# Order of the two sample-batch halves in the cross-attention value and transpose steps, across the bank plan, PE, ACT and DVE

A Trainium2 kernel in raw Bass, reviewed for correctness before it was run.

## The reference

~~~python
import jax
import jax.numpy as jnp
from jax import lax
import numpy as np
D_MODEL = 1024
BATCH = 1
SEQ = 512
DEPTH = 1
DEC_BATCH = 8
DEC_SEQ = 1
PAST_LEN = 1024
PAGE_SIZE = 128
MIX_WIDTH = D_MODEL
RWKV_WIDTH = MIX_WIDTH // 2
RWKV_HEAD = 64
RWKV_HEADS = RWKV_WIDTH // RWKV_HEAD
W_LORA = 64
A_LORA = 64
G_LORA = 128
RWKV_COLS = 3 * RWKV_WIDTH + W_LORA + A_LORA + G_LORA
SWA_WIDTH = MIX_WIDTH - RWKV_WIDTH
SWA_HEAD = 64
SWA_HEADS = SWA_WIDTH // SWA_HEAD
SWA_KV_HEADS = 2
KV_WIDTH = SWA_KV_HEADS * SWA_HEAD
SWA_COLS = SWA_WIDTH + 2 * KV_WIDTH
IN_COLS = RWKV_COLS + SWA_COLS
WINDOW = 128
BLOCK = 128
ROPE_THETA = 10000.0
MEM_TOKENS = 256
X_HEADS = 4
X_HEAD = 128
X_WIDTH = X_HEADS * X_HEAD
N_GROUPS = 4
EXPERTS_PER_GROUP = 8
TOP_K = 2
EXPERT_HIDDEN = 128
NORM_EPS = 1e-5
GN_EPS = 64e-5
L2_EPS = 1e-12
kernel_name = 'hymba_rwkv7_swa_sink_hmoe_step'
F32 = jnp.float32
def rms_norm(x, gain):
    xf = x.astype(F32)
    y = xf * lax.rsqrt(jnp.mean(xf * xf, axis=-1, keepdims=True) + NORM_EPS)
    return (y * gain.astype(F32)).astype(x.dtype)
def rope(x, pos):
    dh = x.shape[-1]
    half = dh // 2
    inv_freq = ROPE_THETA ** (-jnp.arange(half, dtype=F32) * 2.0 / dh)
    ang = pos.astype(F32)[:, None] * inv_freq[None, :]
    cos = jnp.cos(ang)[None, :, None, :]
    sin = jnp.sin(ang)[None, :, None, :]
    xf = x.astype(F32)
    x1, x2 = xf[..., :half], xf[..., half:]
    return jnp.concatenate([x1 * cos - x2 * sin, x2 * cos + x1 * sin], axis=-1).astype(x.dtype)
def rwkv7_time_mix(p, shift_prev, wkv0, lp):
    B, T, _ = p.shape
    C = RWKV_WIDTH
    pf = p.astype(F32)
    prev = jnp.concatenate([shift_prev.astype(F32)[:, None, :], pf[:, :-1]], axis=1)
    xm = pf + (prev - pf) * lp['mu_shift'].astype(F32)
    r = xm[..., :C]
    k = xm[..., C:2 * C]
    v = xm[..., 2 * C:3 * C]
    o = 3 * C
    xw = xm[..., o:o + W_LORA]
    xa = xm[..., o + W_LORA:o + W_LORA + A_LORA]
    xg = xm[..., o + W_LORA + A_LORA:]
    w = -jax.nn.softplus(-(lp['w_decay0'].astype(F32) + jnp.tanh(xw) @ lp['w_decay_up'].astype(F32))) - 0.5
    decay = jnp.exp(-jnp.exp(w))
    a = jax.nn.sigmoid(lp['a0'].astype(F32) + xa @ lp['w_a_up'].astype(F32))
    g = jax.nn.sigmoid(xg) @ lp['w_g_up'].astype(F32)
    def heads(t):
        return t.reshape(B, T, RWKV_HEADS, RWKV_HEAD)
    kk = heads(k * lp['k_k'].astype(F32))
    kk = kk / jnp.maximum(jnp.sqrt(jnp.sum(kk * kk, axis=-1, keepdims=True)), L2_EPS)
    k = k * (1.0 + (a - 1.0) * lp['k_a'].astype(F32))
    rh, wh, kh, vh, ah = heads(r), heads(decay), heads(k), heads(v), heads(a)
    seq = (jnp.moveaxis(rh, 1, 0), jnp.moveaxis(wh, 1, 0), jnp.moveaxis(kh, 1, 0),
           jnp.moveaxis(vh, 1, 0), jnp.moveaxis(-kk, 1, 0), jnp.moveaxis(kk * ah, 1, 0))
    def step(S, inp):
        r_t, w_t, k_t, v_t, a_t, b_t = inp
        sa = jnp.einsum('bhij,bhj->bhi', S, a_t)
        S = S * w_t[:, :, None, :] + sa[..., None] * b_t[:, :, None, :] + v_t[..., None] * k_t[:, :, None, :]
        return S, jnp.einsum('bhij,bhj->bhi', S, r_t)
    S_final, y = lax.scan(step, wkv0.astype(F32), seq)
    y = jnp.moveaxis(y, 0, 1)
    mu = jnp.mean(y, axis=-1, keepdims=True)
    var = jnp.mean(jnp.square(y - mu), axis=-1, keepdims=True)
    yn = ((y - mu) * lax.rsqrt(var + GN_EPS)).reshape(B, T, C)
    yn = yn * lp['ln_x_w'].astype(F32) + lp['ln_x_b'].astype(F32)
    bonus = jnp.sum(rh * kh * lp['r_k'].astype(F32), axis=-1, keepdims=True) * vh
    out = (yn + bonus.reshape(B, T, C)) * g
    return out.astype(p.dtype), p[:, -1], S_final.astype(wkv0.dtype)
def sink_softmax(s, sink):
    hkv, gq = s.shape[-4], s.shape[-3]
    col = jnp.broadcast_to(sink.astype(F32).reshape(hkv, gq, 1, 1), s.shape[:-1] + (1,))
    return jax.nn.softmax(jnp.concatenate([s, col], axis=-1), axis=-1)[..., :-1]
def swa_banded(q, k, v, sink):
    B, T, Hq, Dh = q.shape
    Hkv = k.shape[2]
    G = Hq // Hkv
    NB = T // BLOCK
    qb = q.reshape(B, NB, BLOCK, Hkv, G, Dh).astype(F32)
    def band(t):
        tb = t.reshape(B, NB, BLOCK, Hkv, Dh)
        prev = jnp.concatenate([jnp.zeros_like(tb[:, :1]), tb[:, :-1]], axis=1)
        return jnp.concatenate([prev, tb], axis=2)
    kc, vc = band(k), band(v)
    s = jnp.einsum('bnqkgd,bnskd->bnkgqs', qb, kc.astype(F32)) * (Dh ** -0.5)
    i = jnp.arange(BLOCK)[:, None]
    j = jnp.arange(2 * BLOCK)[None, :]
    diff = i + BLOCK - j
    blk = jnp.arange(NB)[:, None, None]
    valid = (diff >= 0) & (diff < WINDOW) & ((blk > 0) | (j >= BLOCK))
    s = jnp.where(valid[None, :, None, None], s, -jnp.inf)
    pr = sink_softmax(s, sink)
    o = jnp.einsum('bnkgqs,bnskd->bnqkgd', pr.astype(v.dtype), vc)
    return o.reshape(B, T, Hq * Dh)
def swa_with_buffer(q, k, v, pos, k_past, v_past, sink):
    B, T, Hq, Dh = q.shape
    Hkv = k.shape[2]
    G = Hq // Hkv
    WB = k_past.shape[1]
    kc = jnp.concatenate([k_past.astype(k.dtype), k], axis=1)
    vc = jnp.concatenate([v_past.astype(v.dtype), v], axis=1)
    kpos = jnp.concatenate([pos[0] - WB + jnp.arange(WB, dtype=jnp.int32), pos])
    diff = pos[:, None] - kpos[None, :]
    valid = (diff >= 0) & (diff < WINDOW)
    qg = q.reshape(B, T, Hkv, G, Dh).astype(F32)
    s = jnp.einsum('btkgd,bskd->bkgts', qg, kc.astype(F32)) * (Dh ** -0.5)
    s = jnp.where(valid, s, -jnp.inf)
    pr = sink_softmax(s, sink)
    o = jnp.einsum('bkgts,bskd->btkgd', pr.astype(vc.dtype), vc)
    return o.reshape(B, T, Hq * Dh), kc[:, -WB:], vc[:, -WB:]
def hybrid_mixer(h, pos, shift_prev, wkv0, k_past, v_past, lp):
    B, T, _ = h.shape
    proj = h @ lp['w_in']
    p_rwkv = proj[..., :RWKV_COLS]
    p_swa = proj[..., RWKV_COLS:]
    y_rwkv, new_shift, new_wkv = rwkv7_time_mix(p_rwkv, shift_prev, wkv0, lp)
    q = rope(p_swa[..., :SWA_WIDTH].reshape(B, T, SWA_HEADS, SWA_HEAD), pos)
    k = rope(p_swa[..., SWA_WIDTH:SWA_WIDTH + KV_WIDTH].reshape(B, T, SWA_KV_HEADS, SWA_HEAD), pos)
    v = p_swa[..., SWA_WIDTH + KV_WIDTH:].reshape(B, T, SWA_KV_HEADS, SWA_HEAD)
    if k_past is None:
        y_swa = swa_banded(q, k, v, lp['attn_sink'])
        wb = min(WINDOW, T)
        new_k, new_v = k[:, T - wb:], v[:, T - wb:]
    else:
        y_swa, new_k, new_v = swa_with_buffer(q, k, v, pos, k_past, v_past, lp['attn_sink'])
    y = jnp.concatenate([y_rwkv, y_swa.astype(y_rwkv.dtype)], axis=-1) @ lp['w_out']
    return y, new_shift, new_wkv, new_k, new_v
def memory_kv(mem, lp):
    B, M, _ = mem.shape
    mn = rms_norm(mem, lp['norm_mem'])
    mk = (mn @ lp['w_ck']).reshape(B, M, X_HEADS, X_HEAD)
    mv = (mn @ lp['w_cv']).reshape(B, M, X_HEADS, X_HEAD)
    return mk, mv
def memory_cross_attention(h, mk, mv, lp):
    B, T, _ = h.shape
    q = (h @ lp['w_cq']).reshape(B, T, X_HEADS, X_HEAD)
    s = jnp.einsum('bthd,bshd->bhts', q.astype(F32), mk.astype(F32)) * (X_HEAD ** -0.5)
    pr = jax.nn.softmax(s, axis=-1)
    o = jnp.einsum('bhts,bshd->bthd', pr.astype(mv.dtype), mv).reshape(B, T, X_WIDTH)
    return o @ lp['w_co']
def hierarchical_moe(h, lp):
    B, T, D = h.shape
    hf = h.reshape(B * T, D)
    lg = (hf @ lp['w_group_router'] + lp['b_group_router']).astype(F32)
    pg = jax.nn.softmax(lg, axis=-1)
    gsel = jnp.argmax(lg, axis=-1)
    onehot_g = jax.nn.one_hot(gsel, N_GROUPS, dtype=F32)
    p_sel = jnp.sum(pg * onehot_g, axis=-1)
    le = (hf @ lp['w_expert_router'] + lp['b_expert_router']).astype(F32)
    le = le.reshape(-1, N_GROUPS, EXPERTS_PER_GROUP)
    le_sel = jnp.take_along_axis(le, gsel[:, None, None], axis=1)[:, 0]
    top_v, top_i = lax.top_k(le_sel, TOP_K)
    top_w = jax.nn.softmax(top_v, axis=-1)
    gate_e = jnp.sum(jax.nn.one_hot(top_i, EXPERTS_PER_GROUP, dtype=F32) * top_w[..., None], axis=1)
    gate = onehot_g[:, :, None] * (p_sel[:, None] * gate_e)[:, None, :]
    out = jnp.zeros((B * T, D), h.dtype)
    for gi in range(N_GROUPS):
        hg = jnp.einsum('nd,edf->nef', hf, lp['w_exp_gate'][gi])
        hu = jnp.einsum('nd,edf->nef', hf, lp['w_exp_up'][gi])
        act = jax.nn.silu(hg) * hu * gate[:, gi, :, None].astype(hf.dtype)
        out = out + jnp.einsum('nef,efd->nd', act, lp['w_exp_down'][gi])
    return out.reshape(B, T, D)
def decoder_layer(x, pos, shift_prev, wkv0, k_past, v_past, mem_k, mem_v, lp):
    y, new_shift, new_wkv, new_k, new_v = hybrid_mixer(rms_norm(x, lp['norm_mix']), pos, shift_prev, wkv0, k_past, v_past, lp)
    x = x + y
    x = x + memory_cross_attention(rms_norm(x, lp['norm_cross']), mem_k, mem_v, lp)
    x = x + hierarchical_moe(rms_norm(x, lp['norm_ffn']), lp)
    return x, new_shift, new_wkv, new_k, new_v
def setup_inputs(seed: int = 0) -> dict:
    key = jax.random.key(seed)
    ks = iter(jax.random.split(key, 64))
    L = DEPTH
    G, E, FH = N_GROUPS, EXPERTS_PER_GROUP, EXPERT_HIDDEN
    wb = min(WINDOW, PAST_LEN)
    def nrm(shape, scale=1.0):
        return jax.random.normal(next(ks), shape, F32) * scale
    def gain(shape):
        return 1.0 + 0.1 * jax.random.normal(next(ks), shape, F32)
    def unif(shape, lo, hi):
        return jax.random.uniform(next(ks), shape, F32, lo, hi)
    return {
        'x_prompt': nrm((BATCH, SEQ, D_MODEL)),
        'x_sample': nrm((DEC_BATCH, DEC_SEQ, D_MODEL)),
        'mem_prompt': nrm((BATCH, MEM_TOKENS, D_MODEL)),
        'state_rwkv_shift': nrm((L, DEC_BATCH, RWKV_COLS)),
        'state_rwkv_wkv': nrm((L, DEC_BATCH, RWKV_HEADS, RWKV_HEAD, RWKV_HEAD), 0.5),
        'cache_swa_k': nrm((L, DEC_BATCH, wb, SWA_KV_HEADS, SWA_HEAD)),
        'cache_swa_v': nrm((L, DEC_BATCH, wb, SWA_KV_HEADS, SWA_HEAD)),
        'cache_mem_k': nrm((L, DEC_BATCH, MEM_TOKENS, X_HEADS, X_HEAD)),
        'cache_mem_v': nrm((L, DEC_BATCH, MEM_TOKENS, X_HEADS, X_HEAD)),
        'norm_mix': gain((L, D_MODEL)),
        'w_in': nrm((L, D_MODEL, IN_COLS), D_MODEL ** -0.5),
        'mu_shift': unif((L, RWKV_COLS), 0.0, 1.0),
        'w_decay0': unif((L, RWKV_WIDTH), -6.0, -1.0),
        'w_decay_up': nrm((L, W_LORA, RWKV_WIDTH), 0.5 * W_LORA ** -0.5),
        'a0': nrm((L, RWKV_WIDTH), 0.1),
        'w_a_up': nrm((L, A_LORA, RWKV_WIDTH), A_LORA ** -0.5),
        'w_g_up': nrm((L, G_LORA, RWKV_WIDTH), G_LORA ** -0.5),
        'k_k': 0.85 + nrm((L, RWKV_WIDTH), 0.1),
        'k_a': gain((L, RWKV_WIDTH)),
        'r_k': nrm((L, RWKV_HEADS, RWKV_HEAD), 0.1),
        'ln_x_w': gain((L, RWKV_WIDTH)),
        'ln_x_b': nrm((L, RWKV_WIDTH), 0.01),
        'attn_sink': nrm((L, SWA_HEADS), 0.5),
        'w_out': nrm((L, MIX_WIDTH, D_MODEL), MIX_WIDTH ** -0.5),
        'norm_cross': gain((L, D_MODEL)),
        'norm_mem': gain((L, D_MODEL)),
        'w_cq': nrm((L, D_MODEL, X_WIDTH), D_MODEL ** -0.5),
        'w_ck': nrm((L, D_MODEL, X_WIDTH), D_MODEL ** -0.5),
        'w_cv': nrm((L, D_MODEL, X_WIDTH), D_MODEL ** -0.5),
        'w_co': nrm((L, X_WIDTH, D_MODEL), X_WIDTH ** -0.5),
        'norm_ffn': gain((L, D_MODEL)),
        'w_group_router': nrm((L, D_MODEL, G), D_MODEL ** -0.5),
        'b_group_router': nrm((L, G), 0.01),
        'w_expert_router': nrm((L, D_MODEL, G * E), D_MODEL ** -0.5),
        'b_expert_router': nrm((L, G * E), 0.01),
        'w_exp_gate': nrm((L, G, E, D_MODEL, FH), D_MODEL ** -0.5),
        'w_exp_up': nrm((L, G, E, D_MODEL, FH), D_MODEL ** -0.5),
        'w_exp_down': nrm((L, G, E, FH, D_MODEL), FH ** -0.5),
        'norm_final': gain((D_MODEL,)),
    }
def reference(x_prompt, x_sample, mem_prompt, state_rwkv_shift, state_rwkv_wkv, cache_swa_k, cache_swa_v,
              cache_mem_k, cache_mem_v, norm_mix, w_in, mu_shift, w_decay0, w_decay_up, a0, w_a_up, w_g_up,
              k_k, k_a, r_k, ln_x_w, ln_x_b, attn_sink, w_out, norm_cross, norm_mem, w_cq, w_ck, w_cv, w_co,
              norm_ffn, w_group_router, b_group_router, w_expert_router, b_expert_router, w_exp_gate,
              w_exp_up, w_exp_down, norm_final):
    bp = x_prompt.shape[0]
    pos_p = jnp.arange(x_prompt.shape[1], dtype=jnp.int32)
    pos_s = PAST_LEN + jnp.arange(x_sample.shape[1], dtype=jnp.int32)
    xp, xs = x_prompt, x_sample
    p_shift, p_wkv, p_k, p_v, p_mk, p_mv = [], [], [], [], [], []
    s_shift, s_wkv, s_k, s_v = [], [], [], []
    for l in range(DEPTH):
        lp = dict(norm_mix=norm_mix[l], w_in=w_in[l], mu_shift=mu_shift[l], w_decay0=w_decay0[l],
                  w_decay_up=w_decay_up[l], a0=a0[l], w_a_up=w_a_up[l], w_g_up=w_g_up[l], k_k=k_k[l],
                  k_a=k_a[l], r_k=r_k[l], ln_x_w=ln_x_w[l], ln_x_b=ln_x_b[l], attn_sink=attn_sink[l],
                  w_out=w_out[l], norm_cross=norm_cross[l], norm_mem=norm_mem[l], w_cq=w_cq[l], w_ck=w_ck[l],
                  w_cv=w_cv[l], w_co=w_co[l], norm_ffn=norm_ffn[l], w_group_router=w_group_router[l],
                  b_group_router=b_group_router[l], w_expert_router=w_expert_router[l],
                  b_expert_router=b_expert_router[l], w_exp_gate=w_exp_gate[l], w_exp_up=w_exp_up[l],
                  w_exp_down=w_exp_down[l])
        mk_p, mv_p = memory_kv(mem_prompt, lp)
        shift0 = jnp.zeros((bp, RWKV_COLS), xp.dtype)
        wkv_init = jnp.zeros((bp, RWKV_HEADS, RWKV_HEAD, RWKV_HEAD), state_rwkv_wkv.dtype)
        xp, sh, wk, kn, vn = decoder_layer(xp, pos_p, shift0, wkv_init, None, None, mk_p, mv_p, lp)
        p_shift.append(sh); p_wkv.append(wk); p_k.append(kn); p_v.append(vn); p_mk.append(mk_p); p_mv.append(mv_p)
        xs, sh, wk, kn, vn = decoder_layer(xs, pos_s, state_rwkv_shift[l], state_rwkv_wkv[l], cache_swa_k[l],
                                           cache_swa_v[l], cache_mem_k[l], cache_mem_v[l], lp)
        s_shift.append(sh); s_wkv.append(wk); s_k.append(kn); s_v.append(vn)
    y_prompt = rms_norm(xp, norm_final)
    y_sample = rms_norm(xs, norm_final)
    prompt_shift = jnp.stack(p_shift)
    prompt_wkv = jnp.stack(p_wkv)
    prompt_swa_k = jnp.stack(p_k)
    prompt_swa_v = jnp.stack(p_v)
    prompt_mem_k = jnp.stack(p_mk)
    prompt_mem_v = jnp.stack(p_mv)
    sample_shift = jnp.stack(s_shift)
    sample_wkv = jnp.stack(s_wkv)
    sample_swa_k = jnp.stack(s_k)
    sample_swa_v = jnp.stack(s_v)
    return (y_prompt, y_sample, prompt_shift, prompt_wkv, prompt_swa_k, prompt_swa_v, prompt_mem_k,
            prompt_mem_v, sample_shift, sample_wkv, sample_swa_k, sample_swa_v)
_drawn_inputs = setup_inputs
def setup_inputs(seed=0):
    import zlib
    import numpy as np
    out = dict(_drawn_inputs(seed))
    spreads = {}
    factors = {'ln_x_b': 3.876, 'attn_sink': 5.949, 'b_group_router': 32.1, 'b_expert_router': 3.473}
    for name, (base, spread) in spreads.items():
        noise = np.random.default_rng([zlib.crc32(name.encode()), seed]).standard_normal(out[name].shape)
        drawn = base * np.exp(spread * noise) if base else spread * noise
        out[name] = jnp.asarray(drawn.astype(out[name].dtype))
    for name, factor in factors.items():
        out[name] = (out[name] * factor).astype(out[name].dtype)
    return out
~~~

## The kernel before

This version passed the check below.

Parts that the change does not touch are left out, as marked.

~~~python
from contextlib import ExitStack
import numpy as np
import concourse.bass as bass
from concourse import mybir
F32 = mybir.dt.float32
I32 = mybir.dt.int32
U32 = mybir.dt.uint32
ALU = mybir.AluOpType
ACT = mybir.ActivationFunctionType
X = mybir.AxisListType.X
P = 128
D = 1024
KD = D // P
SEQ = 512
NS = 8
NT = SEQ + NS
HALF = NT // 2
TILES = SEQ // P
H = 8
HD = 64
PAIRS = H // 2
CH = 64
NCH = SEQ // CH
RW = 14
SW = 6
RCOLS = RW * P
MT = 256
XH = 4
EPS = 1e-5
GN_EPS = 64e-5
L2_EPS = 1e-12
KAPPA = float(np.exp(-0.5))
NEG = -1e30
NE = 32
FH = 128
PAIRS_E = 2 * NT
BS = 64
BSHIFT = BS.bit_length() - 1
OVER = (PAIRS_E - 1) // BS
NBLK = NE + OVER
COUNT = max(NBLK, BS)
MISC = COUNT + 16
BANKS = 8
PAR_ROWS = (("mu_shift", 14), ("w_decay0", 4), ("a0", 4), ("k_k", 4), ("k_a", 4), ("r_k", 4), ("ln_x_w", 4),
            ("ln_x_b", 4))
FRONT_ORDER = [("proj", 12), ("proj", 13), ("proj", 14), ("lora_in", 0), ("proj", 15), ("mT", 0), ("lora", 0), ("mem", 0),
# ... lines 47 to 50 left out
RECUR_ORDER = [("tok", 0, 0), ("AB", 0, 0), ("AB", 0, 1), ("N0", 0, 0), ("level", 0, 0), ("level", 0, 1),
# ... lines 52 to 65 left out
CROSS_ORDER = (("xs", 0), ("qrow", 0), ("xs", 1), ("qb", 0), ("xp", 0), ("qb", 1), ("xs", 2), ("qb", 2), ("xp", 1),
               ("qb", 3), ("qb", 4), ("xs", 3), ("xp", 2), ("qb", 5), ("qb", 6), ("xp", 3), ("qb", 7))
WC_ORDER = ("csT", 0, "cpT", 1, "co", 2, "coT", 3, 4)
# ... lines 69 to 78 left out
def bank_plan():
    g = [(("par",), "v"), (("shift_in",), "v")]
    for t in range(TILES + 1):
        g += [(("xT", t, i), "v") for i in range(2)]
    for what, n in FRONT_ORDER:
        if what == "proj":
            g += [(("proj", n, s), "a") for s in range(2)]
        elif what == "mT":
            g += [(("mT", t, i), "v") for t in range(2) for i in range(2)]
        elif what == "lora":
            g += [((key, c, s), "a") for key in ("lora_w", "lora_a") for c in range(4) for s in range(2)]
        elif what == "mem":
            g += [((key, t), "a") for key in ("mk", "mv", "mkT") for t in range(2)]
        elif what == "sums":
            g += [(("norm_k", n, s), "a") for s in range(2)] + [(("bonus", n, s), "v") for s in range(2)]
    g += [(("shift_out", i), "a") for i in range(4)]
    g += [(("svec", i), "a") for i in range(6)]
    g += [(("tokV", t), "a") for t in range(TILES)]
    for what, t, n in RECUR_ORDER:
        if what == "level":
            for q in range(2):
                if n > 0:
                    g += [(("XM", t, q, n), "v")]
                if n < 4:
                    g += [(("MM", t, q, n), "a")]
                if n < 5:
                    g += [(("NN", t, q, n), "v" if n % 2 else "a")]
        else:
            g += {"tok": [(("tok", t, i), "a") for i in range(3)],
                  "AB": [(("AB", t, h), "v") for h in range(4 * n, 4 * n + 4)],
                  "N0": [(("N0", t, q), "a") for q in range(2)],
                  "fin": [(("akv", t), "v"), (("G", t), "v"), (("WT", t), "a")],
                  "U": [(("U", t, n, 0), "v"), (("U", t, n, 1), "v")],
                  "S": [(("S", t, n), "v")],
                  "Y": [(("Y", t), "a")],
                  "sample": [],
                  "rq": [(("rq", t, n), "v")],
                  "rk": [(("rka", t, n), "v"), (("rkb", t, n), "v")],
                  "vk": [(("vtok",), "a"), (("kvout",), "a")],
                  "ws": [(("s", t, e, i), "v") for e in range(2) for i in range(2)],
                  "wp": [(("pT", t, i), "a") for i in range(4)] + [(("o", t), "a")]}[what]
    g += [(("wkvT",), "a"), (("ysT",), "v")]
    g += [(("mean", c, s), "v") for c in range(4) for s in range(2)]
    g += [(("gate", c, s), "a") for c in range(4) for s in range(2)]
    g += [(("qd", e), "v") for e in range(2)]
    g += [(("var", c, s), "a") for c in range(4) for s in range(2)]
    g += [(("kT", i), "a") for i in range(2)]
    g += [(("ss", e), "v") for e in range(2)]
    g += [(("ssT",), "v")]
    g += [(("spT",), "v"), (("so",), "v")]
    g += projected_rows("wo", "xT2")
    g += [(("q", h, s), "a") for h in range(XH) for s in range(2)]
    for step in CROSS_ORDER:
        what, n = step
        g += {"xs": [(("xs", n, i), "a") for i in range(2)],
              "xp": [(("xpT", n, i), "a") for i in range(2)] + [(("xo", n), "a")],
              "qrow": [(("qrow",), "a")],
              "qb": [(("qb", n), "v")]}[what]
    for step in WC_ORDER:
        if step in ("csT", "cpT"):
            g += [((step,), "v")]
        elif step == "co":
            g += [(("co", i), "a") for i in (1, 0)]
        elif step == "coT":
            g += [(("coT", i), "v") for i in (1, 0)]
        else:
            g += [(("wc", step, n), "v") for n in range(2)]
            if step >= 1:
                g += [(("xT3", step - 1, i), "v") for i in range(2)]
    g += [(("xT3", TILES, i), "v") for i in range(2)]
    g += [(("route", t), "v") for t in range(TILES + 1)]
    g += [(("ranks",), "v"), (("slots",), "v")]
    return g
def small_kernel(nc, A, O):
    plan = bank_plan()
    place = {key: n for n, (key, _) in enumerate(plan)}
    rank, count = {}, {"v": 0, "a": 0}
    for key, e in plan:
        count[e] += 1
        rank[key] = (e, count[e])
    with ExitStack() as ctx:
        def sem(name):
            return ctx.enter_context(nc.semaphore(name))
        arena = ctx.enter_context(nc.sbuf_tensor("arena", [P, 53166], F32))
        at = {}
        def region(name, words, start=None):
            if start is None:
                start = at["_end"]
                at["_end"] = start + words
            at[name] = start
            return arena[:, start:start + words]
        at["_end"] = 0
        ident = region("ident", P)
        bones = region("bones", P)
        maskAB = region("maskAB", 4 * P).rearrange("p (a t) -> p a t", a=4)
        swamask = region("swamask", 2 * P)
        tri = region("tri", P)
        sel = region("sel", 5 * P).rearrange("p (a t) -> p a t", a=5)
        cosT = region("cosT", NT)
        sinT = region("sinT", NT)
        misc = region("misc", MISC)
        gains = region("gains", 4 * KD).rearrange("p (a k) -> p a k", a=4)
        par = region("par", 48)
        small = region("small", 64)
        lora = region("lora", 512)
        gup = region("gup", 512)
        mkT = region("mkT", XH * MT).rearrange("p (h s) -> p h s", h=XH)
        mv = region("mv", 2 * 512).rearrange("p (t n) -> p t n", t=2)
        stat = region("stat", 64)
        stats = [stat[:, 32 * i:32 * i + 32] for i in range(2)]
        sinks = region("sinks", 2 * H)
        saved = region("saved", RW * 9).rearrange("p (j n) -> p j n", j=RW)
        shiftS = region("shiftS", RW * NS).rearrange("p (j n) -> p j n", j=RW)
        PC = region("PC", 32).rearrange("p (c n) -> p c n", c=4)
        wS = region("wS", 32).rearrange("p (c n) -> p c n", c=4)
        hA = region("hA", KD * NT).rearrange("p (k n) -> p k n", k=KD)
        hB = region("hB", KD * NT).rearrange("p (k n) -> p k n", k=KD)
        ring = [region(f"ring{i}", 4096) for i in range(3)]
        PR = region("PR", RW * (NT + 1)).rearrange("p (j n) -> p j n", j=RW)
        SQ = region("SQ", SW * NT).rearrange("p (j n) -> p j n", j=SW)
        B0 = region("B0", 4 * NT).rearrange("p (c n) -> p c n", c=4)
        B1 = region("B1", 4 * NT).rearrange("p (c n) -> p c n", c=4)
        xreg = region("x", 5 * D)
        x = xreg.rearrange("p (t n) -> p t n", t=5)
        tokV = region("tokV", TILES * 512).rearrange("p (t n) -> p t n", t=TILES)
        STr = region("ST", 9 * 256)
        ST = STr.rearrange("p (s c i) -> p s c i", s=9, c=4)
# ... lines 206 to 230 left out
        WT = ring[2][:, 2560:3072].rearrange("p (c t) -> p c t", c=4)
        Ut = ring[2][:, 3072:3584]
        yT = hB
        SS = arena[:, at["hB"] + 2080:at["hB"] + 2080 + 2048].rearrange("p (i j) -> p i j", i=32)
# ... lines 235 to 243 left out
        RK = [hA.rearrange("p k n -> p (k n)")[:, i * NT:(i + 1) * NT] for i in range(2)]
# ... lines 245 to 259 left out
        QD = STr[:, 1024:1088].rearrange("p (b c e) -> p b c e", b=NS, c=4)
# ... lines 261 to 281 left out
        NW = len(wslots)
# ... lines 283 to 308 left out
        RC = route_region(6 * NE)
# ... lines 310 to 312 left out
        J = 2 * T5
# ... lines 314 to 333 left out
        banks = [ctx.enter_context(nc.psum_tensor(f"bank{i}", [P, 512], F32)) for i in range(BANKS)]
        vec_d = nc.dram_tensor("vec_d", (6, NS, 512), F32, kind="Internal").ap()
        hn_d = nc.dram_tensor("hn_d", (NT, D), F32, kind="Internal").ap()
        pair_d = nc.dram_tensor("pair_d", (PAIRS_E, D), F32, kind="Internal").ap()
        ys_d = nc.dram_tensor("ys_d", (NS, 512), F32, kind="Internal").ap()
# ... lines 339 to 438 left out
        PARC = {}
# ... lines 440 to 471 left out
        def _(sp):
# ... lines 473 to 591 left out
            for t in range(T5):
                R = tile_rows(t)
# ... lines 594 to 624 left out
            for t in range(T5):
                R = tile_rows(t)
                sp.dma_start(ydt[t][0:R, :, :], prow_d[t * P:t * P + R]).then_inc(s_yl[t], 16)
            for t in range(T5):
                R = tile_rows(t)
# ... lines 630 to 724 left out
        def _(pe):
# ... lines 726 to 741 left out
            for t in range(TILES + 1):
                R = tile_rows(t)
# ... lines 744 to 970 left out
            def window_scores(t, _):
                k0 = max(t - 1, 0) * P
                W = (t + 1) * P - k0
# ... lines 974 to 1054 left out
            def output_share(t, n, chunks, start):
                R = tile_rows(t)
# ... lines 1057 to 1085 left out
            def rows_transposed(key, first, t):
                R = tile_rows(t)
# ... lines 1088 to 1098 left out
                    output_share(t, n, recurrence, False)
                    close()
                if t >= 1:
                    rows_transposed("xT2", 0, t - 1)
            rows_transposed("xT2", 0, TILES)
            weights_in(pe, ("w_cq",))
            done(pe, ("xT2", 4, 1))
            for h in range(XH):
                for s in range(2):
                    o = reuse(pe, ("q", h, s))
                    for k in range(KD):
                        mm(o[:, 0:HALF], weights(("w_cq",))[:, k, h * P:(h + 1) * P],
                           hA[:, k, s * HALF:(s + 1) * HALF], k == 0, k == KD - 1)
                    close()
            done(pe, ("q", 3, 1))
            def prompt_scores(t):
                for i in range(2):
                    o = reuse(pe, ("xs", t, i))
                    for n in range(2):
                        mm(o[:, n * MT:(n + 1) * MT], qT[:, 2 * i + n, t * P:(t + 1) * P], mkT[:, 2 * i + n, :])
                    close()
            def prompt_values(t):
                pe.wait_ge(s_prob, 6 + t)
                sm = Sm[(5 + t) % 2][:, 0:1024].rearrange("p (h s) -> p h s", h=XH)
                for i in range(2):
                    o = reuse(pe, ("xpT", t, i))
                    for n in range(2):
                        for a in range(2):
                            tr(o[:, (2 * n + a) * P:(2 * n + a + 1) * P], sm[:, 2 * i + n, a * P:(a + 1) * P])
                    close()
                done(pe, ("xpT", t, 1))
                o = reuse(pe, ("xo", t))
                for h in range(XH):
                    for a in range(2):
                        mm(o[:, h * P:(h + 1) * P], mv[:, a, h * P:(h + 1) * P], PTc[:, h, a, :], a == 0, a == 1)
                close()
            def sample_queries(_):
                o = reuse(pe, ("qrow",))
                for h in range(XH):
                    tr(o[0:NS, h * P:(h + 1) * P], qT[:, h, SEQ:NT])
                close()
            def query_everywhere(b):
                done(pe, ("qrow",))
                o = reuse(pe, ("qb", b))
                mm(o[:, :], ident[0:NS, b:b + 1].to_broadcast([NS, P]), qrow)
                close()
            for what, n in CROSS_ORDER:
                {"xs": prompt_scores, "xp": prompt_values, "qrow": sample_queries, "qb": query_everywhere}[what](n)
            def sample_scores_T():
                pe.wait_ge(s_ksum, NS)
                o = reuse(pe, ("csT",))
                for st in range(2):
                    tr(o[0:32, st * P:(st + 1) * P], csS[:, st, :])
                close()
            def sample_weights_T():
                pe.wait_ge(s_prob, 10)
                o = reuse(pe, ("cpT",))
                for st in range(2):
                    tr(o[:, st * 32:(st + 1) * 32], Sm[1][0:32, st * P:(st + 1) * P])
                close()
            def sample_values():
                done(pe, ("cpT",))
                for i in (1, 0):
                    for b in range(4 * i, 4 * i + 4):
                        pe.wait_ge(s_kvr[b], 32)
                    o = reuse(pe, ("co", i))
                    for st in range(2):
                        for j in range(4):
                            mm(o[32 * j:32 * j + 32, :], cpS[:, st, :], cache_of(4 * i + j)[:, st, :], st == 0, st == 1)
                    close()
            def sample_outputs_T():
                for i in (1, 0):
                    done(pe, ("co", i))
                    o = reuse(pe, ("coT", i))
                    for h in range(XH):
                        tr(o[:, h * P:(h + 1) * P], coS[i][:, h * P:(h + 1) * P])
                    close()
            def cross_output(t):
                R = tile_rows(t)
                if t == TILES:
                    done(pe, ("coT", 0))
                for n in range(2):
                    o = reuse(pe, ("wc", t, n))
                    for h in range(XH):
                        mm(o[0:R, :], yT[:, h, t * P:t * P + R], weights(("w_co",), 4)[:, h, n * 512:(n + 1) * 512],
                           h == 0, h == XH - 1)
                    close()
                if t >= 1:
                    rows_transposed("xT3", 5, t - 1)
            done(pe, ("xo", 3))
            weights_in(pe, ("w_co",))
            for step in WC_ORDER:
                if step == "csT":
                    sample_scores_T()
                elif step == "cpT":
                    sample_weights_T()
                elif step == "co":
                    sample_values()
                elif step == "coT":
                    sample_outputs_T()
                else:
                    cross_output(step)
            rows_transposed("xT3", 5, TILES)
            done(pe, ("xT3", 4, 1))
            pe.wait_ge(s_rw, 16 * 4)
            for t in range(T5):
                R = tile_rows(t)
                o = reuse(pe, ("route", t))
                for k in range(KD):
                    mm(o[0:R, 0:36], hA[:, k, t * P:t * P + R], wr[:, k, :], k == 0, k == KD - 1)
                close()
            pe.wait_ge(s_mk, 1)
            o = reuse(pe, ("ranks",))
            for t in range(T5):
                later = T5 - t
                mm(o[:, (t + 1) * NE:(T5 + 1) * NE].rearrange("p (u e) -> p u e", u=later), onesm,
                   Mk[:, t, :].unsqueeze(1).to_broadcast([P, later, NE]), t == 0, t == T5 - 1)
                mm(o[:, t * NE:(t + 1) * NE], tri, Mk[:, t, :], False, True)
            close()
            pe.wait_ge(s_slot, 1)
            o = reuse(pe, ("slots",))
            for j in range(J):
                mm(o[0:BS, 0:NBLK], in_row[:, j, :], in_block[:, j, :], j == 0, j == J - 1)
            close()
            done(pe, ("slots",))
            bX, bG, bA = banks[0], [banks[2], banks[6]], banks[3]
            bY = [banks[4], banks[5]]
            def rows_T(i, b, r):
                pe.wait_ge(s_gx[i % NB3], r * 32 + (i // NB3 * 16 + 16))
                if b is not None:
                    pe.wait_ge(s_vx, b)
                transposes(i % NB3).then_inc(s_pX, 1)
            def transposes(i):
                xk = xg[i].rearrange("p (q k) -> p k q", k=KD)
# ... lines 1233 to 1294 left out
        def _(act):
# ... lines 1296 to 1301 left out
            for t in range(TILES + 1):
                R = tile_rows(t)
# ... lines 1304 to 1416 left out
                    o = filled(act, ("Y", t))
                    if t == 0:
                        act.wait_ge(s_bv, 4)
                    act.copy(yT[:, 0:4, t * P:(t + 1) * P], o[:, :].rearrange("p (c t) -> p c t", c=4)) \
                        .then_inc(evac["a"], 1)
            o = filled(act, ("wkvT",))
            act.copy(wkvO, o[0:64, :]).then_inc(evac["a"], 1)
            act.wait_ge(s_kvw, 32)
            act.wait_ge(s_newkv, 32)
            for c in range(4):
                for s in range(2):
                    o = filled(act, ("gate", c, s))
                    act.copy(gateS[:, c, s * HALF:(s + 1) * HALF], o[:, 0:HALF]).then_inc(evac["a"], 1)
            for c in range(4):
                for s in range(2):
                    o = filled(act, ("var", c, s))
                    act.activation(ydev[:, c, s * HALF:(s + 1) * HALF], o[:, 0:HALF], ACT.Sqrt, scale=1.0 / HD,
                                   bias=small[:, 40:41]).then_inc(evac["a"], 1)
            for i in range(2):
                o = filled(act, ("kT", i))
                act.copy(kTs[:, 4 * i:4 * i + 4, :], o[:, :].rearrange("p (b s) -> p b s", b=4)) \
                    .then_inc(evac["a"], 1)
            exps(4, 64, 1, P, True)
            def row_norm(key, t):
                R = tile_rows(t)
                done(act, (key, t, 1))
                ms = small[0:R, t:t + 1]
                link(act.activation(junk[0:R, :], x[0:R, t, :], ACT.Square, accum_out=ms))
                act.activation(ms, ms, ACT.Sqrt, scale=1.0 / D, bias=small[0:R, 41:42]).then_inc(s_sq2, 1)
            for t in range(T5):
                row_norm("wo", t)
            for h in range(XH):
                for s in range(2):
                    o = filled(act, ("q", h, s))
                    act.copy(qT[:, h, s * HALF:(s + 1) * HALF], o[:, 0:HALF]).then_inc(evac["a"], 1)
            for what, n in CROSS_ORDER:
                if what == "xs":
                    act.wait_ge(s_max, 6 + n)
                    stat = stats[(5 + n) % 2]
                    sm = Sm[(5 + n) % 2][:, 0:1024].rearrange("p (h s) -> p h s", h=XH)
                    for i in range(2):
                        o = bank(("xs", n, i))
                        for h in (2 * i, 2 * i + 1):
                            ins = act.activation(sm[:, h, :], o[:, (h % 2) * MT:(h % 2 + 1) * MT], ACT.Exp,
                                                 scale=P ** -0.5, bias=stat[:, 8 + h:9 + h],
                                                 accum_out=stat[:, 16 + h:17 + h])
                        ins.then_inc(evac["a"], 1)
                elif what == "xp":
                    for i in range(2):
                        o = filled(act, ("xpT", n, i))
                        act.copy(PTc[:, 2 * i:2 * i + 2, :, :], o[:, :].rearrange("p (n a q) -> p n a q", n=2, a=2)) \
                            .then_inc(evac["a"], 1)
                    o = filled(act, ("xo", n))
                    act.copy(yT[:, 0:4, n * P:(n + 1) * P], o[:, :].rearrange("p (c q) -> p c q", c=4)) \
                        .then_inc(evac["a"], 1)
                elif what == "qrow":
                    o = filled(act, ("qrow",))
                    act.copy(qrow, o[0:NS, :]).then_inc(evac["a"], 1)
            for step in WC_ORDER:
                if step == "csT":
                    exps(9, 32, 1, MT, False)
                elif step == "co":
                    for i in (1, 0):
                        o = filled(act, ("co", i))
                        act.copy(coS[i], o[:, :]).then_inc(evac["a"], 1)
                elif step not in ("cpT", "coT"):
                    row_norm("wc", step)
            act.wait_ge(s_exp1, 1)
            act.activation(Ta[:, :, 0:4], Ta[:, :, 0:4], ACT.Exp).then_inc(s_exp2, 1)
            act.wait_ge(s_exp1, 2)
            act.activation(ee, ee, ACT.Exp).then_inc(s_exp2, 1)
            bG, bA, bY = [banks[2], banks[6]], banks[3], banks[5]
            def act_block(i, b, r, first=False):
                act.wait_ge(s_pG, b + 1)
                act.activation(silu, bG[i % 2][0:BS, 0:FH], ACT.Silu).then_inc(s_as, 1)
                act.wait_ge(s_pA, b + 1)
                act.copy(actT, bA[:, 0:BS]).then_inc(s_aa, 1)
                act.wait_ge(s_pY, b + 1)
                if not first:
                    act.wait_ge(s_ys[i], r * 16)
                act.copy(yb[i][:, 512:1024], bY[0:BS, :]).then_inc(s_ay, 1)
            for i in range(NB3):
                act_block(i, i, 0, True)
            with act.Fori(1, NE // NB3) as it:
                for i in range(NB3):
                    act_block(i, it * NB3 + i, it)
            beyond = act.value_load(eidI[0:1, OVER:OVER + 1], min_val=0, max_val=OVER)
            with act.If(beyond > 0):
                act.wait_ge(s_ys[0], 16 * (NE // NB3))
                with act.Fori(0, OVER) as n:
                    act.wait_ge(s_oP, n * 4 + 2)
                    act.activation(silu, bG[0][0:BS, 0:FH], ACT.Silu).then_inc(s_oA, 1)
                    act.wait_ge(s_oP, n * 4 + 3)
                    act.copy(actT, bA[:, 0:BS]).then_inc(s_oA, 1)
                    act.wait_ge(s_oP, n * 4 + 4)
                    act.copy(yb[0][:, 512:1024], bY[0:BS, :]).then_inc(s_oA, 1)
            with act.Else():
                act.wait_ge(s_pY, NE)
            for t in range(T5):
                R = tile_rows(t)
                act.wait_ge(s_comb, t + 1)
                ms = small[0:R, t:t + 1]
                link(act.activation(junk[0:R, :], x[0:R, t, :], ACT.Square, accum_out=ms))
                act.activation(ms, ms, ACT.Sqrt, scale=1.0 / D, bias=small[0:R, 41:42]).then_inc(s_sq3, 1)
        @block.vector
        def _(dve):
            chain = [0]
            def link(ins):
                chain[0] += 1
                ins.then_inc(v_ch, 1)
                dve.wait_ge(v_ch, chain[0])
            tt, ts, stt = dve.tensor_tensor, dve.tensor_scalar, dve.scalar_tensor_tensor
            link(dve.memset(PR[:, :, 0:1], 0.0))
            link(dve.memset(small[:, 40:41], GN_EPS))
            dve.memset(small[:, 41:42], EPS).then_inc(s_eps, 1)
            o = filled(dve, ("par",))
            dve.tensor_copy(par[:, 0:42], o[:, 0:42]).then_inc(evac["v"], 1)
            o = filled(dve, ("shift_in",))
            dve.tensor_copy(shiftS, o[:, 0:RW * NS].rearrange("p (j n) -> p j n", j=RW)).then_inc(evac["v"], 1)
            def first_rows(t):
                R = tile_rows(t) if t < 5 else P
                rows = x[0:R, t, :] if t < 5 else memX[:, t - 5, :]
                dve.wait_ge(s_sq, t + 1)
                ms = small[0:R, t:t + 1]
                link(dve.reciprocal(ms, ms))
                ts(rows, rows, ms, None, ALU.mult).then_inc(s_xn, 1)
            def first_gained(t):
                R = tile_rows(t)
# ... lines 1545 to 1577 left out
            def before_sums(c, mixed):
                dve.wait_ge(s_mix, mixed)
                R_, K_ = PR[:, c, 1:1 + NT], PR[:, 4 + c, 1:1 + NT]
# ... lines 1581 to 1590 left out
            def after_sums(c):
                R_, K_ = PR[:, c, 1:1 + NT], PR[:, 4 + c, 1:1 + NT]
# ... lines 1593 to 1628 left out
            for c in range(4):
                V_ = PR[:, 8 + c, 1:1 + NT]
# ... lines 1631 to 1654 left out
            def window_tile(t):
                W = P if t == 0 else 2 * P
# ... lines 1657 to 1785 left out
            o = filled(dve, ("so",))
            dve.tensor_copy(yT[:, 4:8, SEQ:NT], o[:, 0:32].rearrange("p (c b) -> p c b", c=4)) \
                .then_inc(evac["v"], 1)
            def residual(key, first, gi, hkey, t):
                R = tile_rows(t)
                if key == "wo":
                    dve.wait_ge(s_xr[t], 16)
                for n in range(2):
                    o = filled(dve, (key, t, n))
                    ns = slice(n * 512, (n + 1) * 512)
                    tt(x[0:R, t, ns], x[0:R, t, ns], o[0:R, :], ALU.add).then_inc(evac["v"], 1)
                if t >= 1:
                    gained(hkey, t - 1, gi)
                dve.wait_ge(s_sq2, first + t + 1)
                ms = small[0:R, t:t + 1]
                link(dve.reciprocal(ms, ms))
                if t >= 2 and key == "wc":
                    dve.wait_ge(s_hn[t % 2], 16 * (t // 2))
                ts(xn[t % 2][0:R, :], x[0:R, t, :], ms, None, ALU.mult).then_inc(s_xn2, 1)
            def gained(hkey, t, gi):
                R = tile_rows(t)
                for i in range(2):
                    o = filled(dve, (hkey, t, i))
                    g = gains[:, gi, 4 * i:4 * i + 4].unsqueeze(2).to_broadcast([P, 4, R])
                    tt(hA[:, 4 * i:4 * i + 4, t * P:t * P + R],
                       o[:, :].rearrange("p (k n) -> p k n", k=4)[:, :, 0:R], g, ALU.mult).then_inc(evac["v"], 1)
            dve.wait_ge(s_kvw, 32)
            for t in range(T5):
                residual("wo", 0, 2, "xT2", t)
            gained("xT2", TILES, 2)
            for what, n in CROSS_ORDER:
                if what == "xs":
                    stat = stats[(5 + n) % 2]
                    for i in range(2):
                        o = filled(dve, ("xs", n, i))
                        link(dve.tensor_reduce(stat[:, 2 * i:2 * i + 2], o[:, :].rearrange("p (n s) -> p n s", n=2), X,
                                               ALU.max))
                    ts(stat[:, 8:8 + XH], stat[:, 0:XH], -(P ** -0.5), None, ALU.mult).then_inc(s_max, 1)
                    if n > 0:
                        normalise(4 + n, P, XH, MT, None)
                    if n == TILES - 1:
                        normalise(5 + n, P, XH, MT, None)
                elif what == "qb":
                    o = filled(dve, ("qb", n))
                    dve.wait_ge(s_kvr[n], 16)
                    tt(prods[n % 2], cache_of(n), o[:, :].unsqueeze(1).to_broadcast([P, 2, 512]), ALU.mult) \
                        .then_inc(evac["v"], 1)
                    done(dve, ("qb", n))
                    dve.tensor_reduce(csS[:, :, 4 * n:4 * n + 4],
                                      prods[n % 2].rearrange("p a (h d) -> p a h d", h=XH), X, ALU.add) \
                        .then_inc(s_ksum, 1)
            for step in WC_ORDER:
                if step == "csT":
                    o = filled(dve, ("csT",))
                    ts(Sm[1][0:32, 0:MT], o[0:32, 0:MT], P ** -0.5, None, ALU.mult).then_inc(evac["v"], 1)
                    done(dve, ("csT",))
                    softmax(9, 32, 1, MT, None)
                elif step == "cpT":
                    normalise(9, 32, 1, MT, None)
                    o = filled(dve, ("cpT",))
                    dve.tensor_copy(cpS, o[:, 0:64].rearrange("p (a n) -> p a n", a=2)).then_inc(evac["v"], 1)
                elif step == "coT":
                    for i in (1, 0):
                        o = filled(dve, ("coT", i))
                        for h in range(XH):
                            lo = h * P + 16 * i + h
                            ins = dve.tensor_copy(yT[:, h, SEQ + 4 * i:SEQ + 4 * i + 4], o[:, lo:lo + 109:36])
                        ins.then_inc(evac["v"], 1)
                elif step != "co":
                    residual("wc", 5, 3, "xT3", step)
            gained("xT3", TILES, 3)
            link(dve.memset(Lg, 0.0))
            dve.memset(onesm, 1.0)
            link(dve.memset(zer, 1.0))
            for t in range(T5):
                R = tile_rows(t)
                o = filled(dve, ("route", t))
                tt(Lg[0:R, t, :], o[0:R, 0:36], rbias[0:R, :], ALU.add).then_inc(evac["v"], 1)
            done(dve, ("route", 4))
            def wide(a, n):
                return a.unsqueeze(2).to_broadcast([P, T5, n])
            def first_max(src, n, top, out):
                io = iota[:, 0:n].unsqueeze(1).to_broadcast([P, T5, n])
                link(dve.tensor_reduce(top, src, X, ALU.max))
                link(tt(out, src, wide(top, n), ALU.is_lt))
                link(stt(out, out, 100.0, io, ALU.mult, ALU.add))
                link(dve.tensor_reduce(mi, out, X, ALU.min))
                link(tt(out, io, wide(mi, n), ALU.is_equal))
            lg, le = Lg[:, :, 0:4], Lg[:, :, 4:36]
            first_max(lg, 4, gmx, ohg)
            tt(Ta[:, :, 0:4], lg, wide(gmx, 4), ALU.subtract).then_inc(s_exp1, 1)
            dve.wait_ge(s_exp2, 1)
            link(dve.tensor_reduce(psel, Ta[:, :, 0:4], X, ALU.add))
            link(dve.reciprocal(psel, psel))
            link(ts(ohg, ohg, -NEG, NEG, ALU.mult, ALU.add))
            for t in range(T5):
                tt(Le[:, t, :].rearrange("p (g e) -> p g e", g=4), le[:, t, :].rearrange("p (g e) -> p g e", g=4),
                   ohg[:, t, :].unsqueeze(2).to_broadcast([P, 4, 8]), ALU.add)
            link(dve.memset(small[:, 44:45], 0.0))
            first_max(Le, NE, m1, oh[0])
            link(stt(Le, oh[0], NEG, Le, ALU.mult, ALU.add))
            first_max(Le, NE, m2, oh[1])
            tt(ee, m2, m1, ALU.subtract).then_inc(s_exp1, 1)
            for j in range(2):
                link(tt(oh[j], oh[j], wide(valid, NE), ALU.mult))
            tt(Mk, oh[0], oh[1], ALU.add).then_inc(s_mk, 1)
            dve.wait_ge(s_exp2, 2)
            link(ts(m1, ee, 1.0, None, ALU.add))
            link(dve.reciprocal(m1, m1))
            link(tt(cw[0], m1, psel, ALU.mult))
            link(tt(cw[1], cw[0], ee, ALU.mult))
            o = filled(dve, ("ranks",))
            dve.tensor_copy(RC, o[:, 0:6 * NE]).then_inc(evac["v"], 1)
            done(dve, ("ranks",))
            cnt_e = RC[:, T5 * NE:]
            link(ts(nb, cnt_e, float(BS - 1), None, ALU.add))
            link(dve.tensor_copy(nbI, nb))
            link(ts(nbI, nbI, BSHIFT, None, ALU.arith_shift_right))
            link(dve.tensor_copy(nb, nbI))
            link(ts(nb, nb, -1.0, 0.0, ALU.add, ALU.max))
            link(dve.tensor_tensor_scan(cum, zer, nb, 0.0, ALU.mult, ALU.add))
            link(tt(nb, cum, nb, ALU.subtract))
            link(stt(nb, nb, float(NE - 1), iota[:, 0:NE], ALU.add, ALU.subtract))
            rk = RC[:, 0:T5 * NE].rearrange("p (t e) -> p t e", t=T5)
            link(ts(far, rk, float(BS), None, ALU.is_ge))
# ... lines 1911 to 1978 left out
            def combined(t):
                R = tile_rows(t)
# ... lines 1981 to 1984 left out
            def final_rows(t):
                R = tile_rows(t)
# ... lines 1987 to 1996 left out
_INS = ['x_prompt', 'x_sample', 'mem_prompt', 'state_rwkv_shift', 'state_rwkv_wkv', 'cache_swa_k', 'cache_swa_v',
# ... lines 1998 to 2001 left out
_OUTS = [('y_prompt', (1, 512, 1024)), ('y_sample', (8, 1, 1024)), ('prompt_shift', (1, 1, 1792)),
# ... lines 2003 to 2006 left out
def tables():
# ... lines 2008 to 2022 left out
    cos = np.tile(np.cos(ang), (4, 1))
    sin = np.tile(np.concatenate([-np.sin(ang), np.sin(ang)]), (2, 1))
# ... lines 2025 to 2031 left out
def kernel(**inputs):
# ... lines 2033 to 2036 left out
    for name in _INS:
        a = np.ascontiguousarray(inputs[name])
        arrays[f"in_{name}"] = a
        A[name] = nc.dram_tensor(f"in_{name}", a.shape, mybir.dt.from_np(a.dtype), kind="ExternalInput").ap()
    c = tables()
    arrays["in_tables"] = c
    A["c_tables"] = nc.dram_tensor("in_tables", c.shape, F32, kind="ExternalInput").ap()
    for name, shape in _OUTS:
        O[name] = nc.dram_tensor(f"out_{name}", shape, F32, kind="ExternalOutput").ap()
# ... lines 2046 to 2049 left out
~~~

## The change

The sample rows' cross-attention values are computed in two groups of four batches, `("co", i)`, and transposed into `yT` through `("coT", i)`. The change runs group 0 before group 1 in the bank plan and in all three engine programs. This matches the order in which the query and score steps walk the batches, so the group whose inputs are touched first is also consumed first. Banks, ranks and evacuation counts follow from `bank_plan`, so no other table changes.

~~~diff
--- before.py
+++ after.py
@@ -137,11 +137,11 @@
     for step in WC_ORDER:
         if step in ("csT", "cpT"):
             g += [((step,), "v")]
         elif step == "co":
-            g += [(("co", i), "a") for i in (1, 0)]
+            g += [(("co", i), "a") for i in (0, 1)]
         elif step == "coT":
-            g += [(("coT", i), "v") for i in (1, 0)]
+            g += [(("coT", i), "v") for i in (0, 1)]
         else:
             g += [(("wc", step, n), "v") for n in range(2)]
             if step >= 1:
                 g += [(("xT3", step - 1, i), "v") for i in range(2)]
@@ -1157,18 +1157,18 @@
                     tr(o[:, st * 32:(st + 1) * 32], Sm[1][0:32, st * P:(st + 1) * P])
                 close()
             def sample_values():
                 done(pe, ("cpT",))
-                for i in (1, 0):
+                for i in (0, 1):
                     for b in range(4 * i, 4 * i + 4):
                         pe.wait_ge(s_kvr[b], 32)
                     o = reuse(pe, ("co", i))
                     for st in range(2):
                         for j in range(4):
                             mm(o[32 * j:32 * j + 32, :], cpS[:, st, :], cache_of(4 * i + j)[:, st, :], st == 0, st == 1)
                     close()
             def sample_outputs_T():
-                for i in (1, 0):
+                for i in (0, 1):
                     done(pe, ("co", i))
                     o = reuse(pe, ("coT", i))
                     for h in range(XH):
                         tr(o[:, h * P:(h + 1) * P], coS[i][:, h * P:(h + 1) * P])
@@ -1475,9 +1475,9 @@
             for step in WC_ORDER:
                 if step == "csT":
                     exps(9, 32, 1, MT, False)
                 elif step == "co":
-                    for i in (1, 0):
+                    for i in (0, 1):
                         o = filled(act, ("co", i))
                         act.copy(coS[i], o[:, :]).then_inc(evac["a"], 1)
                 elif step not in ("cpT", "coT"):
                     row_norm("wc", step)
@@ -1844,9 +1844,9 @@
                     normalise(9, 32, 1, MT, None)
                     o = filled(dve, ("cpT",))
                     dve.tensor_copy(cpS, o[:, 0:64].rearrange("p (a n) -> p a n", a=2)).then_inc(evac["v"], 1)
                 elif step == "coT":
-                    for i in (1, 0):
+                    for i in (0, 1):
                         o = filled(dve, ("coT", i))
                         for h in range(XH):
                             lo = h * P + 16 * i + h
                             ins = dve.tensor_copy(yT[:, h, SEQ + 4 * i:SEQ + 4 * i + 4], o[:, lo:lo + 109:36])
~~~

## The check

The check is the build for the chip, then a run in the instruction-level simulator with its race detector on. The run must end, and the outputs must be finite and agree with the reference within bounds. The ways it can end:

A. it passes
B. a data race: two accesses to the same memory (SBUF, PSUM or DRAM) that nothing orders, a PSUM bank conflict among them
C. a semaphore race: a wait that different increments can meet, or an increment or clear that is not ordered with a wait and can change what the wait sees
D. deadlock or hang: instructions wait on each other for ever, whether the build finds the cycle, the simulator stops, or the run times out
E. NaN or inf turns up in an output or on the way
F. wrong values: finite, but they differ from the reference by more than the check allows
G. a read of memory that was never written or still holds another tile's data, or an access out of bounds
H. the build refuses the kernel: no space, an operand or instruction that the hardware rules do not allow, or a check of the builder such as low-precision accumulation
I. the chip stops the program with an error

## The review, before the run

**Least trusted place: the wait before the sample row of `cross_output`.**
- `cross_output(4)` reads `yT[:, h, t * P:t * P + R]` with R = 8, so columns 512 to 519 of chunks 0 to 3.
- DVE writes these columns in the `coT` step: group 0 fills 512 to 515 and group 1 fills 516 to 519 (`SEQ + 4 * i:SEQ + 4 * i + 4`).
- The guard is `if t == TILES: done(pe, ("coT", 0))`, which the diff leaves alone.
- `rank` counts evacuations in plan order. Under the old order `coT 0` was last, so its rank implied `coT 1`. Under the new order `coT 0` is first and `coT 1` has a rank one higher. The guard now passes with group 1 possibly still to be copied.

**Does another PE wait cover group 1?** Numbering the plan from `csT` = 0:

| Entries | Positions |
|---|---|
| csT | 0 |
| wc 0 | 1, 2 |
| cpT | 3 |
| wc 1 | 4, 5 |
| xT3 0 | 6, 7 |
| co 0, co 1 | 8, 9 |
| wc 2 | 10, 11 |
| xT3 1 | 12, 13 |
| coT 0, coT 1 | 14, 15 |
| wc 3 | 16, 17 |
| xT3 2 | 18, 19 |
| wc 4 | 20, 21 |
| xT3 3 | 22, 23 |

- With eight rotating banks, `reuse` for wc 4 (20, 21) needs entries 12 and 13. These are the `gained("xT3", 1)` copies, which DVE runs before `coT`.
- `reuse` for 16 to 19 needs entries 8 to 11, also earlier than `coT 1`.
- The first reuse that needs position 15 is entry 23, after the wc 4 matmuls have read `yT`.
- `rows_transposed("xT3", 5, 2)` in `cross_output(3)` should wait for the eighth `s_xn2`. DVE gives that at the end of `residual("wc", ..., 2)`, just before the `coT` step.
- `done(pe, ("co", 1))` orders PE after ACT's copy into `coS[1]`, not after DVE's copy into `yT`.
- PE's own transposes into `("coT", 1)` come before the read in program order, but that says nothing of DVE's later copy.

So nothing visible orders DVE's write of `yT[:, h, 516:520]` before PE's read. The distance in time is also short. After the eighth `s_xn2`, DVE has eight small PSUM copies to make while PE has roughly the eight transposes of xT3 2. A detector that follows semaphores reports it whatever the timing. Without one, stale finite bytes could reach sample rows 4 to 7.

**Plan against engines.** The plan, PE, ACT and DVE all go (0, 1) for both `co` and `coT`, so ranks match the real evacuation order. Each `filled` and `reuse` counts the same entries, and the totals of `evac["a"]` and `evac["v"]` are unchanged.

**`coS[i]`.** There are two buffers. ACT writes `coS[i]` under `filled(("co", i))`, and PE reads it after `done(pe, ("co", i))`, which names its own group. Safe.

**`cpS`.** PE still waits `done(pe, ("cpT",))` first. Safe.

**Cache values.** Each batch waits `s_kvr[b]` at 32 before its matmuls, so group 0 first is correct if all eight value loads are issued without depending on `co`. The sync-engine program is hidden. If it reloads a cache region on `("co", 0)` alone, that would be a second race of the same kind. A load of batches 0 to 3 held until `("co", 1)` would deadlock, but both groups sit in one step, which makes this unlikely.

**PSUM banks.** Swapping entries 8 with 9 and 14 with 15 only exchanges banks between equals with the same evacuating engine. `first_mm` in `co` covers one 32-row quadrant per j. The PSUM page of the Trainium skill says zero regions are per bank and quadrant, and each quadrant still starts its own chain for each j. Safe.

**Indices.** `lo = h * P + 16 * i + h` and the destination depend on i, not on order. Shapes and numerics are untouched.

Chances: A 5%, B 85%, C 1%, D 4%, E 0.5%, F 3%, G 1%, H 0.3%, I 0.2%.

Forecast: B

## The result

The version failed with a data race.

~~~text
RaceCondition: Single-core race (core 0)
READ(arena) without proper synchronization with prior op WRITE(arena) which is DVE instruction #538, but this READ is only synchronized with DVE instructions through #537.
Prior Instruction I-6500 : DVE TensorCopy wait:S[psum_full]>=474 out=[dt.float32@arena_set+11186:[[53166, 128], [1, 4]]] in=[dt.float32@bank1_set+16:[[512, 128], [36, 4]]] 
Current Instruction I-3732 :  PE Matmult wait:S[emptied_by_vector]>=231 out=[dt.float32@bank6_set:[[512, 8], [1, 512]]] in=[dt.float32@arena_set+14830:[[53166, 128], [1, 512]], dt.float32@arena_set+11182:[[53166, 128], [1, 8]]] start_tensor_calc=True stop_tensor_calc=False tile_size=(128, 32) tile_position=(0, 0) 
~~~

## The repair

A later version passed the same check. Against the failing version:

~~~diff
--- before.py
+++ after.py
@@ -1170,19 +1170,19 @@
                 for i in (0, 1):
                     done(pe, ("co", i))
                     o = reuse(pe, ("coT", i))
                     for h in range(XH):
                         tr(o[:, h * P:(h + 1) * P], coS[i][:, h * P:(h + 1) * P])
                     close()
             def cross_output(t):
                 R = tile_rows(t)
                 if t == TILES:
-                    done(pe, ("coT", 0))
+                    done(pe, ("coT", 1))
                 for n in range(2):
                     o = reuse(pe, ("wc", t, n))
                     for h in range(XH):
                         mm(o[0:R, :], yT[:, h, t * P:t * P + R], weights(("w_co",), 4)[:, h, n * 512:(n + 1) * 512],
                            h == 0, h == XH - 1)
                     close()
                 if t >= 1:
                     rows_transposed("xT3", 5, t - 1)
             done(pe, ("xo", 3))
~~~

## Why

**The fault.** The unchanged guard in `cross_output` no longer names the last sample copy:
- `if t == TILES:` / `done(pe, ("coT", 0))`

`small_kernel` gives each key a rank from its position in `bank_plan`, counted separately for each evacuating engine. The counter that guards PSUM evacuation rises in the order in which DVE runs its steps. With the old order `(1, 0)`, `("coT", 0)` was the later of the two groups, so waiting for it also covered group 1. The change made the order `(0, 1)` in the plan, PE, ACT and DVE. `("coT", 0)` now has the lower rank and `("coT", 1)` the next one. The same text in the guard therefore covers only group 0.

**The message, decoded.**
- The DVE write starts at arena word 11186 and covers four words. The PE read starts at 11182 and covers eight. The eight words are `yT[:, 0, 512:520]`, the sample columns of chunk 0. The write is the second half of them, `SEQ + 4 * i` with i = 1.
- Its source offset is 16 with step 36. This matches `lo = h * P + 16 * i + h` for h = 0, i = 1, and the slice `lo:lo + 109:36`. So #538 is the first copy of group 1.
- Counting plan entries from `csT` = 0, `("coT", 1)` is entry 15 and `("wc", 4, 0)` is entry 20. They lie five banks apart when eight banks rotate, and the message shows bank1 and bank6. The read, with `start_tensor_calc=True`, is thus the first matmul of `cross_output(4)` with n = 0 and h = 0.
- The read is ordered only through #537. #538 is group 1's first copy and directly follows group 0's last one, the copy that carries the increment. This is what `done(pe, ("coT", 0))` buys. The matmul's wait is `emptied_by_vector` >= 231. 231 is the rank of entry 12, `("xT3", 1, 0)`, on which the bank reuse of entry 20 waits, so `("coT", 0)` has rank 233 and `("coT", 1)` has rank 234.

The other waits do not help. The bank-reuse rule for entry 20 needs entry 12, which DVE evacuates before either `coT` group. `done(pe, ("co", 1))` orders PE after ACT's copy into `coS[1]`, not after DVE's copy into `yT`. PE can pass 233 with group 1 uncopied.

**The repair.** One line becomes `done(pe, ("coT", 1))`. Group 1 is now the last group DVE evacuates, so its rank again implies both groups, and all eight columns of every chunk are written before the read. This is a real cure: it adds the missing order between producer and consumer rather than altering what the checker sees. Nothing else differs in the repaired version, and that version passed.

The reordering in the plan, PE, ACT and DVE stays in the passing version. The new order itself, the swapped banks, the `co` matmuls, the `coS` copies and the `s_kvr` waits are therefore not faults that this check finds.

**What is not settled.** The definitions of `rank`'s users (`done`, `reuse`, `filled`) are left out, so the rank values are inferred from the message. The tool stops at one pair. By the same lines, the other chunks and n = 1 read group 1's columns under the same missing order, but no run shows it reporting them. No run shows whether the values would actually have been stale.

## On a chip

Harm is possible: PE could read columns 516 to 519 of the chunks before DVE writes them, giving sample rows 4 to 7 a wrong cross-attention output. This rests on the code's missing order and on the architecture overview page of the Trainium skill, which says the engines run in parallel and unsynchronised access to the same memory is a real hazard. Whether the timing would lose the race on hardware is not shown.

## The review in hindsight

The review was right, in cause and in letter. The deciding step was to ask what the old guard had meant: "Under the old order `coT 0` was last, so its rank implied `coT 1`." It then looked for any other wait that might cover group 1, and closed each, bank reuse by counting plan entries: the first entry whose `reuse` needs position 15 is 23, after the reads.

The tool message agrees with that count. The unordered write is group 1's first copy, and the read is the first matmul of `cross_output(4)`, five banks on from the write's source as the plan count predicts. The doubt it raised about hidden value loads, waiting on `("co", 0)` or `("co", 1)`, did not come true: the version with only the guard changed passes the same check.

## What to carry to other kernels

When a change reorders producer steps whose completion is counted by rank, look for every wait that names one step but relies on it being the last. Such a wait stays textually valid and can silently cover less. After reordering, recompute for each engine that writes the consumer's region which of its writing steps has the highest rank on that engine's counter, and check that a wait covers that step. Do not count bank-reuse waits or waits on another engine's earlier copy as cover without numbering the entries and tracing which writes each wait follows.
